# Dense feed-forward block: gate and up products with both activation halves in one wide matmul, sums moved to VectorE, and a separate buffer for the last hidden step

A Trainium2 kernel in raw Bass, reviewed for correctness before it was run.

## The reference

~~~python
import jax, jax.numpy as jnp
from jax import lax
import numpy as np
D_MODEL = 1024
BATCH = 1
SEQ = 256
DEPTH = 2
HEAD_DIM = 64
SB_HEADS = (3 * D_MODEL) // (8 * HEAD_DIM)
FOX_HEADS = (3 * D_MODEL) // (8 * HEAD_DIM)
SB_DIM = SB_HEADS * HEAD_DIM
FOX_DIM = FOX_HEADS * HEAD_DIM
POOL_WINDOWS = (2, 4, 8, 16)
POOL_DIM = D_MODEL // 4
POOL_GROUP = POOL_DIM // len(POOL_WINDOWS)
MIX_DIM = SB_DIM + FOX_DIM + POOL_DIM
SPLIT_POINTS = [SB_DIM, 2 * SB_DIM, 3 * SB_DIM,
                3 * SB_DIM + FOX_DIM, 3 * SB_DIM + 2 * FOX_DIM, 3 * SB_DIM + 3 * FOX_DIM,
                3 * SB_DIM + 3 * FOX_DIM + FOX_HEADS]
C_IN = 3 * SB_DIM + 3 * FOX_DIM + FOX_HEADS + POOL_DIM
Q_BLOCK = 128
MEM_LEN = 256
XA_HEADS = 4
XA_HEAD_DIM = D_MODEL // XA_HEADS
D_FF = ((8 * D_MODEL // 3 + 255) // 256) * 256
N_EXPERTS = 8
TOP_K = 2
MOE_BLOCK = 256
N_DENSE = (DEPTH + 1) // 2
N_MOE = DEPTH // 2
EPS = 1e-6
kernel_name = 'hymba_sb_fox_pool_moe_trunk'
def rmsnorm(x, g):
    xf = x.astype(jnp.float32)
    y = xf * lax.rsqrt(jnp.mean(xf * xf, axis=-1, keepdims=True) + EPS)
    return (y * g.astype(jnp.float32)).astype(x.dtype)
def _heads(t, n):
    b, s, _ = t.shape
    return t.reshape(b, s, n, HEAD_DIM).transpose(0, 2, 1, 3)
def _merge_blocks(o):
    nb, b, h, q, dh = o.shape
    return o.transpose(1, 0, 3, 2, 4).reshape(b, nb * q, h * dh)
def stick_breaking_attention(q, k, v):
    _, _, s_len, dh = q.shape
    scale = dh ** -0.5
    s_idx = jnp.arange(s_len)
    def block(i):
        t0 = i * Q_BLOCK
        qb = lax.dynamic_slice_in_dim(q, t0, Q_BLOCK, axis=2)
        z = jnp.einsum('bhqd,bhsd->bhqs', qb, k).astype(jnp.float32) * scale
        t_idx = t0 + jnp.arange(Q_BLOCK)
        mask = s_idx[None, :] < t_idx[:, None]
        log_beta = jax.nn.log_sigmoid(z)
        log_keep = jnp.where(mask, log_beta - z, 0.0)
        later = lax.cumsum(log_keep, axis=3, reverse=True) - log_keep
        w = jnp.where(mask, jnp.exp(log_beta + later), 0.0)
        return jnp.einsum('bhqs,bhsd->bhqd', w.astype(v.dtype), v)
    return _merge_blocks(lax.map(block, jnp.arange(s_len // Q_BLOCK)))
def forgetting_attention(q, k, v, log_f_cum):
    _, _, s_len, dh = q.shape
    scale = dh ** -0.5
    s_idx = jnp.arange(s_len)
    def block(i):
        t0 = i * Q_BLOCK
        qb = lax.dynamic_slice_in_dim(q, t0, Q_BLOCK, axis=2)
        cq = lax.dynamic_slice_in_dim(log_f_cum, t0, Q_BLOCK, axis=2)
        logits = (jnp.einsum('bhqd,bhsd->bhqs', qb, k).astype(jnp.float32) * scale
                  + cq[..., :, None] - log_f_cum[..., None, :])
        t_idx = t0 + jnp.arange(Q_BLOCK)
        mask = s_idx[None, :] <= t_idx[:, None]
        p = jax.nn.softmax(jnp.where(mask, logits, -jnp.inf), axis=-1)
        return jnp.einsum('bhqs,bhsd->bhqd', p.astype(v.dtype), v)
    return _merge_blocks(lax.map(block, jnp.arange(s_len // Q_BLOCK)))
def multiscale_pool(u, pool_w, pool_scale):
    _, s_len, _ = u.shape
    pos = jnp.arange(s_len)
    outs = []
    for g, win in enumerate(POOL_WINDOWS):
        ug = u[..., g * POOL_GROUP:(g + 1) * POOL_GROUP].astype(jnp.float32)
        cs = jnp.cumsum(ug, axis=1)
        cs_prev = jnp.pad(cs, ((0, 0), (win, 0), (0, 0)))[:, :s_len]
        count = jnp.minimum(pos + 1, win).astype(jnp.float32)[None, :, None]
        r = ((cs - cs_prev) / count - ug).astype(u.dtype)
        outs.append(r @ pool_w[g])
    return jnp.concatenate(outs, axis=-1) * pool_scale
def hybrid_mixer(hn, w_in, b_forget, pool_w, pool_scale, w_out):
    proj = hn @ w_in
    sq, sk, sv, fq, fk, fv, f_logit, u = jnp.split(proj, SPLIT_POINTS, axis=-1)
    sb = stick_breaking_attention(_heads(sq, SB_HEADS), _heads(sk, SB_HEADS), _heads(sv, SB_HEADS))
    log_f = jax.nn.log_sigmoid((f_logit + b_forget).astype(jnp.float32))
    log_f_cum = jnp.cumsum(log_f, axis=1).transpose(0, 2, 1)
    fox = forgetting_attention(_heads(fq, FOX_HEADS), _heads(fk, FOX_HEADS), _heads(fv, FOX_HEADS), log_f_cum)
    pool = multiscale_pool(u, pool_w, pool_scale)
    return jnp.concatenate([sb, fox, pool], axis=-1) @ w_out
def memory_cross_attention(hn, mn, wq, wkv, wo):
    b, s_len, _ = hn.shape
    m_len = mn.shape[1]
    q = (hn @ wq).reshape(b, s_len, XA_HEADS, XA_HEAD_DIM)
    k, v = jnp.split(mn @ wkv, 2, axis=-1)
    k = k.reshape(b, m_len, XA_HEADS, XA_HEAD_DIM)
    v = v.reshape(b, m_len, XA_HEADS, XA_HEAD_DIM)
    logits = jnp.einsum('bqhd,bmhd->bhqm', q, k).astype(jnp.float32) * (XA_HEAD_DIM ** -0.5)
    p = jax.nn.softmax(logits, axis=-1)
    o = jnp.einsum('bhqm,bmhd->bqhd', p.astype(v.dtype), v).reshape(b, s_len, D_MODEL)
    return o @ wo
def swiglu(h, w_gate, w_up, w_down):
    return (jax.nn.silu(h @ w_gate) * (h @ w_up)) @ w_down
def moe_swiglu(h, router_w, w_gate, w_up, w_down):
    b, s_len, d = h.shape
    xf = h.reshape(-1, d)
    n_tok = xf.shape[0]
    n_pairs = n_tok * TOP_K
    logits = (xf @ router_w).astype(jnp.float32)
    top_val, top_idx = lax.top_k(logits, TOP_K)
    gates = jax.nn.softmax(top_val, axis=-1)
    e_flat = top_idx.reshape(-1)
    tok_flat = jnp.repeat(jnp.arange(n_tok), TOP_K)
    g_flat = gates.reshape(-1)
    order = jnp.argsort(e_flat)
    e_s, tok_s, g_s = e_flat[order], tok_flat[order], g_flat[order]
    counts = jnp.bincount(e_flat, length=N_EXPERTS)
    padded = ((counts + MOE_BLOCK - 1) // MOE_BLOCK) * MOE_BLOCK
    start = jnp.cumsum(counts) - counts
    pend = jnp.cumsum(padded)
    pstart = pend - padded
    dest = pstart[e_s] + (jnp.arange(n_pairs) - start[e_s])
    n_blocks = -(-n_pairs // MOE_BLOCK) + N_EXPERTS
    n_rows = n_blocks * MOE_BLOCK
    buf_tok = jnp.zeros((n_rows,), jnp.int32).at[dest].set(tok_s.astype(jnp.int32))
    buf_g = jnp.zeros((n_rows,), jnp.float32).at[dest].set(g_s)
    blk_e = jnp.clip(jnp.searchsorted(pend, jnp.arange(n_blocks) * MOE_BLOCK, side='right'), 0, N_EXPERTS - 1)
    xs = xf[buf_tok].reshape(n_blocks, MOE_BLOCK, d)
    def expert_block(args):
        xb, e = args
        return swiglu(xb, w_gate[e], w_up[e], w_down[e])
    ys = lax.map(expert_block, (xs, blk_e)).reshape(n_rows, d)
    ys = ys * buf_g[:, None].astype(ys.dtype)
    out = jnp.zeros((n_tok, d), h.dtype).at[buf_tok].add(ys)
    return out.reshape(b, s_len, d)
def setup_inputs(seed: int = 0) -> dict:
    key = jax.random.key(seed)
    ks = jax.random.split(key, 26)
    f32 = jnp.float32
    def nrm(k, shape, fan_in):
        return jax.random.normal(k, shape, f32) * (fan_in ** -0.5)
    def gain(k, shape):
        return 1.0 + 0.05 * jax.random.normal(k, shape, f32)
    return {
        'x': jax.random.normal(ks[0], (BATCH, SEQ, D_MODEL), f32),
        'mem': jax.random.normal(ks[1], (BATCH, MEM_LEN, D_MODEL), f32),
        'mix_norm_pre': gain(ks[2], (DEPTH, D_MODEL)),
        'mix_norm_post': gain(ks[3], (DEPTH, D_MODEL)),
        'w_in': nrm(ks[4], (DEPTH, D_MODEL, C_IN), D_MODEL),
        'b_forget': 2.0 + 0.5 * jax.random.normal(ks[5], (DEPTH, FOX_HEADS), f32),
        'pool_w': nrm(ks[6], (DEPTH, len(POOL_WINDOWS), POOL_GROUP, POOL_GROUP), POOL_GROUP),
        'pool_scale': 1.0 + 0.1 * jax.random.normal(ks[7], (DEPTH, POOL_DIM), f32),
        'w_out': nrm(ks[8], (DEPTH, MIX_DIM, D_MODEL), MIX_DIM),
        'xa_norm_pre': gain(ks[9], (DEPTH, D_MODEL)),
        'xa_norm_post': gain(ks[10], (DEPTH, D_MODEL)),
        'mem_norm': gain(ks[11], (DEPTH, D_MODEL)),
        'xa_wq': nrm(ks[12], (DEPTH, D_MODEL, D_MODEL), D_MODEL),
        'xa_wkv': nrm(ks[13], (DEPTH, D_MODEL, 2 * D_MODEL), D_MODEL),
        'xa_wo': nrm(ks[14], (DEPTH, D_MODEL, D_MODEL), D_MODEL),
        'ffn_norm_pre': gain(ks[15], (DEPTH, D_MODEL)),
        'ffn_norm_post': gain(ks[16], (DEPTH, D_MODEL)),
        'dense_w_gate': nrm(ks[17], (N_DENSE, D_MODEL, D_FF), D_MODEL),
        'dense_w_up': nrm(ks[18], (N_DENSE, D_MODEL, D_FF), D_MODEL),
        'dense_w_down': nrm(ks[19], (N_DENSE, D_FF, D_MODEL), D_FF),
        'router_w': nrm(ks[20], (N_MOE, D_MODEL, N_EXPERTS), D_MODEL),
        'moe_w_gate': nrm(ks[21], (N_MOE, N_EXPERTS, D_MODEL, D_FF), D_MODEL),
        'moe_w_up': nrm(ks[22], (N_MOE, N_EXPERTS, D_MODEL, D_FF), D_MODEL),
        'moe_w_down': nrm(ks[23], (N_MOE, N_EXPERTS, D_FF, D_MODEL), D_FF),
    }
def reference(x, mem, mix_norm_pre, mix_norm_post, w_in, b_forget, pool_w, pool_scale, w_out,
              xa_norm_pre, xa_norm_post, mem_norm, xa_wq, xa_wkv, xa_wo,
              ffn_norm_pre, ffn_norm_post, dense_w_gate, dense_w_up, dense_w_down,
              router_w, moe_w_gate, moe_w_up, moe_w_down):
    h = x
    for i in range(DEPTH):
        a = hybrid_mixer(rmsnorm(h, mix_norm_pre[i]), w_in[i], b_forget[i], pool_w[i], pool_scale[i], w_out[i])
        h = h + rmsnorm(a, mix_norm_post[i])
        c = memory_cross_attention(rmsnorm(h, xa_norm_pre[i]), rmsnorm(mem, mem_norm[i]),
                                   xa_wq[i], xa_wkv[i], xa_wo[i])
        h = h + rmsnorm(c, xa_norm_post[i])
        hn = rmsnorm(h, ffn_norm_pre[i])
        j = i // 2
        if i % 2 == 0:
            f = swiglu(hn, dense_w_gate[j], dense_w_up[j], dense_w_down[j])
        else:
            f = moe_swiglu(hn, router_w[j], moe_w_gate[j], moe_w_up[j], moe_w_down[j])
        h = h + rmsnorm(f, ffn_norm_post[i])
    return h
_drawn_inputs = setup_inputs
def setup_inputs(seed=0):
    import zlib
    import numpy as np
    out = dict(_drawn_inputs(seed))
    spreads = {}
    factors = {}
    for name, (base, spread) in spreads.items():
        noise = np.random.default_rng([zlib.crc32(name.encode()), seed]).standard_normal(out[name].shape)
        drawn = base * np.exp(spread * noise) if base else spread * noise
        out[name] = __import__('jax').numpy.asarray(drawn.astype(out[name].dtype))
    for name, factor in factors.items():
        out[name] = (out[name] * factor).astype(out[name].dtype)
    return out
~~~

## The kernel before

This version passed the check below.

Parts that the change does not touch are left out, as marked.

~~~python
from contextlib import ExitStack, nullcontext
import numpy as np
import concourse.bass as bass
from concourse import mybir
ALU = mybir.AluOpType
ACT = mybir.ActivationFunctionType
AX_X = mybir.AxisListType.X
F32 = mybir.dt.float32
F32R = mybir.dt.float32r
I32 = mybir.dt.int32
U32 = mybir.dt.uint32
P = 128
D = 1024
SEQ = 256
DEPTH = 2
KT = D // P
TT = SEQ // P
HD = 64
HEADS = 6
MIX = HEADS * HD
PAIRS = HEADS // 2
XH = 4
XHD = D // XH
FF = 2816
FFC = 256
STEPS = FF // FFC
FPS = FFC // P
EXPERTS = 8
WINDOWS = (2, 4, 8, 16)
PAD = WINDOWS[-1]
SMALL_DMAS = 2 + DEPTH * len(WINDOWS)
HALF = 512
BANKS = 8
LOW = -1.0e30
TRI = P + SEQ
RAW = 6
SPLIT = 3
PIECE = KT * FFC
PIECE_DMAS = 1
NORMS = 7
PIECES = 30
MIXER = 3 * STEPS
HALF_BLOCK = P // 2
WIDE = 2 * FFC
WIDE_STEPS = 6
GROUPS = 4
STRAIGHT = {0: 3, 5: 3}
WIDE_SLOTS = {3: P + P // 4, 4: SEQ}
MOST = {1: HALF_BLOCK, 2: P, **WIDE_SLOTS}
TAKEN = 2 * FF // P
FILLED = TAKEN - 2 * WIDE_STEPS
STAGES = [("mixT", 4), ("u", 2), ("f", 1), ("fqk", 6), ("sqk", 6), ("pool", 2), ("v", 6), ("out", 8),
          ("memT", 4), ("xk", 8), ("xv", 8), ("xaT", 4), ("xq", 8), ("xo", 8), ("ffT", 4)]
COUNT = dict(STAGES)
TURNED_BEFORE = {("out", 6): "memT", ("xv", 2): "xaT"}
ORDER = [(name, i) for name, count in STAGES if name not in TURNED_BEFORE.values() for i in range(count)]
# ... lines 57 to 59 left out
SPLIT_STAGES = ("mixT", "pool", "memT", "xaT", "ffT")
MIXED_IN_ORDER = [k for k in range(KT) if k % PAIRS < PAIRS - 1 or k >= 2 * PAIRS] + [PAIRS - 1, 2 * PAIRS - 1]
PIECE_STAGES = ("u", "fqk", "sqk", "v", "out", "xk", "xv", "xq", "xo")
PIECE_TILES = [(name, i) for name in PIECE_STAGES for i in range(0, COUNT[name], 2)]
assert len(PIECE_TILES) == PIECES
PER_LAYER = len(ORDER)
NORMED = ("out", "xo")
# ... lines 67 to 73 left out
MOVER = movers()
C_IDENT, C_EPS, C_FIRST = 0, 128, 132
C_TRI, C_NEG, C_ONES = 132, 260, 388
C_STRICT, C_MIN, C_CAUSAL = 644, 1028, 1412
C_IOTA, C_INV, C_TWICE, C_FOLD, C_END = 1796, 2052, 2564, 2692, 2820
G_MIX, G_XA, G_MEM, G_FF, G_POOL, G_ROWS = 0, 16, 32, 48, 64, 68
GAIN_OF = {"mixT": G_MIX, "xaT": G_XA, "memT": G_MEM, "ffT": G_FF}
C_MOE = (DEPTH - 1) * (PIECES + MIXER) + PIECES
TOTAL = C_MOE + MIXER * EXPERTS
# ... lines 83 to 145 left out
def build(nc, a, out, consts_dram):
    with ExitStack() as ctx:
        def sb(name, shape, dt=F32):
            return ctx.enter_context(nc.sbuf_tensor(name, shape, dt))
        def sem(name):
            return ctx.enter_context(nc.semaphore(name))
        banks = ctx.enter_context(nc.psum_tensor("banks", [P, BANKS, HALF], F32))
# ... lines 153 to 169 left out
        with ExitStack() as before_experts:
            xn = before_experts.enter_context(nc.sbuf_tensor("xn", [P, TT, D], F32))
            phase = before_experts.enter_context(nc.sbuf_tensor("phase", [P, 9 * D], F32))
# ... lines 173 to 178 left out
        ident = cst[:, C_IDENT:C_IDENT + P]
        neg_tri = cst[:, C_TRI:C_TRI + P]
        neg_ones = cst[:, C_NEG:C_NEG + P]
        ones = cst[:, C_ONES:C_ONES + SEQ]
        strict = cst[:, C_STRICT:C_STRICT + TRI]
        low_min = cst[:, C_MIN:C_MIN + TRI]
        causal = cst[:, C_CAUSAL:C_CAUSAL + TRI]
        iota = cst[:, C_IOTA:C_IOTA + SEQ]
        inv_count = cst[:, C_INV:C_INV + 2 * SEQ].rearrange("p (c t) -> p c t", c=2)
        twice = cst[:, C_TWICE:C_TWICE + P]
        fold_plain = cst[:, C_FOLD:C_FOLD + P]
        eps = cst[:, C_EPS:C_EPS + 1]
        def low_rows(half, columns):
            return (eT, eT_low)[half][:, 0:columns // P, P:2 * P]
        def in_blocks(t):
            return t.rearrange("p (g n) -> p g n", n=P)
        def view(t, at, *dims):
            n = int(np.prod(dims))
            flat = t[:, at:at + n]
            if len(dims) == 1:
                return flat
            if len(dims) == 2:
                return flat.rearrange("p (a b) -> p a b", a=dims[0])
            return flat.rearrange("p (a b c) -> p a b c", a=dims[0], b=dims[1])
        def plain(t):
# ... lines 204 to 210 left out
        fox_pT = view(phase, 5376, 2, TRI)
        sb_l = view(phase, 6144, 2, TRI)
        sb_keep = view(phase, 6912, 2, TRI)
        sb_w = view(phase, 7680, 2, TRI)
        forget = view(phase, 8448, 3, SEQ)
        mem_n = view(phase, 0, TT, D)
        xkT = view(phase, 0, KT, SEQ)
        xval = view(phase, 2048, TT, D)
        xqT = view(phase, 4096, KT, SEQ)
        x_p = view(phase, 6144, 2, TT * SEQ)
        x_pT = view(phase, 7168, 2, TT * SEQ)
        silu_g = view(phase, 2048, 2, FFC)
        hidden = view(phase, 2560, 2, FFC)
        y_sb = view(after_heads, 0, 2, D)
        inner = view(after_heads, 2048, 2, WIDE)
        place_g = view(after_heads, 3072, TT, SEQ)
        spread = view(after_heads, 3584, 2, SEQ)
        gpre = after_heads[:, 0:D]
        xT = view(after_heads, D, KT, SEQ)
        eT_high = eT[:, :, :]
        gpost = phase[:, 8192:9216]
        flat_xn = xn[:, :, :].rearrange("p t d -> p (t d)")
        fox_q = view(flat_xn, 0, HEADS, SEQ)
        fox_k = view(phase, 0, HEADS, SEQ)
        flat_res = res[:, :, :].rearrange("p t d -> p (t d)")
# ... lines 236 to 294 left out
        forget_log = sem("forget_log")
        decay_set = sem("decay_set")
        decay_ready = sem("decay_ready")
        pool_ready = sem("pool_ready")
        fox_scored, fox_masked, fox_exp, fox_prob, fox_turned, fox_pt, fox_out, fox_high, fox_mix = (
            sem(f"fox_{n}") for n in ("scored", "masked", "exp", "prob", "turned", "pt", "out", "high", "mix"))
        sb_scored, sb_soft, sb_kept, sb_summed, sb_logw, sb_wt, sb_out, sb_high, sb_mix = (
            sem(f"sb_{n}") for n in ("scored", "soft", "kept", "summed", "logw", "wt", "out", "high", "mix"))
        xa_scored, xa_max, xa_exp, xa_prob, xa_turned, xa_pt, xa_out, xa_high, xa_mix = (
            sem(f"xa_{n}") for n in ("scored", "max", "exp", "prob", "turned", "pt", "out", "high", "mix"))
        mixed = sem("mixed")
        silu_ready = sem("silu_ready")
        hidden_ready = sem("hidden_ready")
        hidden_turned = sem("hidden_turned")
        hT_half, hT_ready = sem("hT_half"), sem("hT_ready")
        gpre_in, router_ready = sem("gpre_in"), sem("router_ready")
        row_gained, row_high, row_low = sem("row_gained"), sem("row_high"), sem("row_low")
        rows_out = sem("rows_out")
        gate_whole, up_whole = sem("gate_whole"), sem("up_whole")
        y_act, y_dve = sem("y_act"), sem("y_dve")
        logits_full = sem("logits_full")
        gap_ready, gap_exp = sem("gap_ready"), sem("gap_exp")
        chosen_ready = sem("chosen_ready")
        rank_full, rank_ready = sem("rank_full"), sem("rank_ready")
        block_full, block_taken = sem("block_full"), sem("block_taken")
# ... lines 320 to 336 left out
        def first_piece(layer):
            return layer * (PIECES + MIXER)
        def before_mixer(layer):
            return PIECES * (layer + 1)
        def wait_used(eng, layer, c, r):
            start = first_piece(layer)
            p = c - start - SPLIT
            if p < 0:
                if layer:
                    eng.wait_ge(mixed, layer * MIXER + p + 1)
                return
            if p < PIECES:
                stage, i = PIECE_TILES[p]
                eng.wait_ge(tile_full, tile(layer, stage, i + 1) + 1)
            if p >= PIECES or not isinstance(r, int) or r:
                eng.wait_ge(mixed, r * RAW + (c - SPLIT - before_mixer(layer) + 1))
        def weights(at, *dims):
            return view(w_high[:, at, :], 0, *dims), view(w_low[:, at, :], 0, *dims)
        def parts_before(layer, stage):
# ... lines 356 to 396 left out
        def wait_mixed(eng, c):
            eng.wait_ge(mixed, MIXER + (c - c_moe + 1))
        def step_at(e, s):
            return STEPS + WIDE_STEPS * e + s
# ... lines 401 to 593 left out
        def _(act):
# ... lines 595 to 601 left out
            def split(layer, c, r=0):
                wait_used(act, layer, c, r)
                act.wait_ge(raw_in[c % RAW], (r + c // RAW + 1) * (16 * PIECE_DMAS))
                move(w_high[:, c % SPLIT, :], raw[:, c % RAW, :]).then_inc(high_ready, 1)
            def inverse_rms(n, t, sums, bias):
                at = slice(2 * n + t, 2 * n + t + 1)
# ... lines 608 to 648 left out
            def memory(layer):
                act.wait_ge(mem_in, 16 * (layer + 1))
                for t in range(TT):
                    rms(norm(layer, 0) + 1, t, mem_n)
            def take_all(layer, stage, start=0, stop=BANKS, last_split=True):
                for i in range(start, min(stop, COUNT[stage])):
                    if (stage, i) in TURNED_BEFORE:
# ... lines 656 to 703 left out
                for i in range(1, XH + 2):
                    if 2 <= i < XH:
                        cross_front(layer, i)
                    if i <= XH:
                        j, n = i - 1, XH * layer + i - 1
                        act.wait_ge(xa_turned, n + 1)
                        move(x_pT[:, j % 2, :], cross_bank(layer, 2 + j % 2)).then_inc(xa_pt, 1)
                    if i >= 2:
                        j, n = i - 2, XH * layer + i - 2
                        act.wait_ge(xa_out, n + 1)
                        move(mix_high[:, 2 * j:2 * j + 2, :].rearrange("p a b -> p (a b)"),
                             cross_bank(layer, 4 + j % 2)).then_inc(xa_high, 1)
            def take_hidden(c, r, n, first=False):
                act.wait_ge(hidden_ready, n + 1)
                if not first:
                    act.wait_ge(mixed, r * RAW + (c + 3 - before_mixer(0)))
                move(hT_high, hidden).then_inc(hT_half, 1)
            def silu(c, r, n, blocks):
                act.wait_ge(mixed, r * RAW + (c + 1 - before_mixer(0)))
                act.activation(silu_g.rearrange("p b f -> p (b f)")[:, 0:blocks * FFC], banks[:, 4, 0:blocks * FFC],
                               ACT.Silu).then_inc(silu_ready, 1)
            def step(layer, c, r, n, blocks, ahead=(0, 1, 2)):
                def split_next(i):
                    if i in ahead:
                        split(layer, c + i + SPLIT, r)
                split_next(0)
                silu(c, r, n, blocks)
                split_next(1)
                take_hidden(c, r, n, 2 not in ahead)
                split_next(2)
            def square_output(layer, c):
                for t in range(TT):
                    if t == 0:
                        act.wait_ge(y_half, 1)
                    else:
                        act.wait_ge(mixed, c + 1 - before_mixer(layer))
                    for hh in range(2):
                        if hh:
                            act.wait_ge(y_taken, 2 * t + 1)
                        rms_part(norm(layer, 5), t, hh, 2, banks[:, 2 * t + hh, :])
            def dense(layer, c):
                step(layer, c, 0, 0, 2, (0, 1))
                step(layer, c + 2, 0, 1, 2)
                with act.Fori(0, (STEPS - 3) // 2) as k:
                    for j in range(2):
                        step(layer, c + 5 + 3 * j, k, k * 2 + (2 + j), 2)
                step(layer, c + MIXER - 4, 0, STEPS - 1, 2)
                act.preload_act_table_set("natural_log_exp_and_others")
                square_output(layer, c + MIXER - 1)
            def take_gathered(e, tokens, columns, at):
                def some(groups):
                    for d in columns:
                        act.wait_ge(gathered, KT * e + d + 1)
                        dst = rows[:, e % 2, d * 2 * SEQ:(d + 1) * 2 * SEQ]
                        dst = dst.rearrange("p (s h) -> p h s" if groups == 1 else "p (h s) -> p h s", h=2)
                        src = banks[:, at(d), :].rearrange("p (h s) -> p h s", h=2)
                        some_slots = slice(0, groups * HALF_BLOCK)
                        move(dst[:, :, some_slots], src[:, :, some_slots]).then_inc(x_ready, 1)
                with act.If(tokens < HALF_BLOCK + 1):
# ... lines 763 to 765 left out
            def ahead(c):
                c += SPLIT
                if c < c_moe + MIXER * EXPERTS:
                    wait_mixed(act, c - SPLIT)
                    act.wait_ge(raw_in[c % RAW], (c // RAW + 1) * (16 * PIECE_DMAS))
                    move(w_high[:, c % SPLIT, :], raw[:, c % RAW, :]).then_inc(high_ready, 1)
            def wide_expert(e, groups):
                slots = slice(0, WIDE_SLOTS[groups])
                following = counts["act"][e + 1] if e + 1 < EXPERTS else None
                def take_silu(s):
                    act.wait_ge(block_taken, taken_at(e, 0, s, blocks_of(s) - 1))
                    whole = silu_wide[:, 0:blocks_of(s), slots]
                    act.activation(whole, whole, ACT.Silu).then_inc(silu_ready, 1)
                def take_hidden(s):
                    act.wait_ge(hidden_ready, step_at(e, s) + 1)
                    if s:
                        wait_mixed(act, piece(e, "down", s - 1, 1 if of_step(s) == 2 else 0))
                    parts = slice(0, blocks_of(s))
                    move(eT_high[:, parts, slots], silu_wide[:, parts, slots]).then_inc(hT_half, 1)
                act.nop().then_inc(rows_out, 2 * WIDE_STEPS)
                for s in range(WIDE_STEPS):
# ... lines 787 to 803 left out
            def expert(e, groups):
# ... lines 805 to 813 left out
                def take_silu(s):
# ... lines 815 to 819 left out
                    act.activation(inner[:, 0:blocks, 0:width(s)], banks[:, at:at + blocks, 0:width(s)],
                                   ACT.Silu).then_inc(silu_ready, 1)
                def take_turned(s):
                    act.wait_ge(hidden_turned, step_at(e, s) + 1)
                    src = turned_of(s, blocks)
                    move(eT_high[:, 0:2 * of_step(s), 0:blocks * P], src).then_inc(hT_half, 1)
                def take_spread(at):
                    act.wait_ge(spread_full, e + 1)
# ... lines 828 to 952 left out
        def _(dve):
# ... lines 954 to 966 left out
            def give_gain(dst, src, at):
                return dve.tensor_tensor(dst, src, gpost[:, at], ALU.mult)
            def add_to_rows(t, rows, inv):
                dve.scalar_tensor_tensor(out=h_res[:, t, :], in0=rows, scalar=inv, in1=h_res[:, t, :], op0=ALU.mult,
                                         op1=ALU.add).then_inc(h_ready, 1)
            def move(out_, in_, scale=1.0):
                return dve.tensor_scalar(out_, in_, scale, None, ALU.mult)
            def low(out_, in_, high, gain=None):
                if gain is None:
                    return dve.tensor_tensor(out_, in_, plain(high), ALU.subtract)
                return dve.scalar_tensor_tensor(out=out_, in0=in_, scalar=gain, in1=plain(high), op0=ALU.mult,
                                                op1=ALU.subtract)
            def split(layer, c, r=0):
                dve.wait_ge(high_ready, r * RAW + (c + 1))
                low(w_low[:, c % SPLIT, :], raw[:, c % RAW, :], w_high[:, c % SPLIT, :]).then_inc(low_ready, 1)
            def take(layer, stage, i):
                n = tile(layer, stage, i)
# ... lines 984 to 988 left out
                elif stage in NORMED:
# ... lines 990 to 992 left out
                    dve.wait_ge(part_squared, parts_before(layer, stage) + i + 1)
                    give_gain(res[:, t, at], banks[:, n % BANKS, 0:FFC], at).then_inc(tile_dve, 1)
                    if i >= COUNT[stage] - TT:
                        dve.wait_ge(tile_dve, MOVER[:n + 1].count(1))
# ... lines 997 to 1000 left out
            def memory(layer):
                for t in range(TT):
                    normed(norm(layer, 0) + 1, t, mem_n, mem_n).then_inc(mem_ready, 1)
            def take_all(layer, stage, start=0, stop=BANKS, last_split=True):
                for i in range(start, min(stop, COUNT[stage])):
                    if (stage, i) in TURNED_BEFORE:
# ... lines 1007 to 1028 left out
            def head_front(layer, i):
# ... lines 1030 to 1037 left out
                dve.tensor_scalar(fox_nmax[:, i % 2, :], fox_max[:, i % 2, :], -1.0, None,
                                  ALU.mult).then_inc(fox_masked, 1)
                dve.wait_ge(sb_soft, n + 1)
                chain(dve.scalar_tensor_tensor(out=sb_keep[:, i % 2, :], in0=head_bank(layer, 2 + i % 3)[:, 0:TRI], scalar=0.0,
                                               in1=sb_l[:, i % 2, :], op0=ALU.max, op1=ALU.add))
                dve.tensor_tensor(sb_keep[:, i % 2, :], sb_keep[:, i % 2, :], strict, ALU.mult).then_inc(sb_kept, 1)
                dve.wait_ge(fox_exp, n + 1)
                chain(dve.reciprocal(fox_inv[:, i % 2, :], fox_sum[:, i % 2, :]))
# ... lines 1046 to 1049 left out
            def heads(layer):
                for i in range(1, HEADS + 2):
# ... lines 1052 to 1060 left out
                    if i >= 2 and i % 2 == 1:
                        pair = (i - 3) // 2
                        dve.wait_ge(sb_high, PAIRS * layer + pair + 1)
                        low(mix_low[:, pair, :], head_bank(layer, 7)[:, 0:SEQ], mix_high[:, pair, :]).then_inc(sb_mix, 1)
                        dve.wait_ge(fox_high, PAIRS * layer + pair + 1)
                        low(mix_low[:, PAIRS + pair, :], head_bank(layer, 6)[:, 0:SEQ],
                            mix_high[:, PAIRS + pair, :]).then_inc(fox_mix, 1)
            def cross_front(layer, i):
                n = XH * layer + i
                dve.wait_ge(xa_scored, n + 1)
                chain(dve.tensor_reduce(x_max[:, i % 2, :], cross_bank(layer, i % 2).rearrange("p (t m) -> p t m", t=TT),
                                        AX_X, ALU.max))
                dve.tensor_scalar(x_nmax[:, i % 2, :], x_max[:, i % 2, :], -1.0, None, ALU.mult).then_inc(xa_max, 1)
                dve.wait_ge(xa_exp, n + 1)
                chain(dve.reciprocal(x_inv[:, i % 2, :], x_sum[:, i % 2, :]))
                for t in range(TT):
                    cols = slice(t * SEQ, t * SEQ + SEQ)
                    ins = dve.tensor_scalar(x_p[:, i % 2, cols], x_p[:, i % 2, cols], x_inv[:, i % 2, t:t + 1],
                                            None, ALU.mult)
                ins.then_inc(xa_prob, 1)
            def xa_heads(layer):
                for i in range(2, XH + 2):
                    if i < XH:
                        cross_front(layer, i)
                    j, n = i - 2, XH * layer + i - 2
                    dve.wait_ge(xa_high, n + 1)
                    both = slice(2 * j, 2 * j + 2)
                    low(mix_low[:, both, :].rearrange("p a b -> p (a b)"), cross_bank(layer, 4 + j % 2),
                        mix_high[:, both, :].rearrange("p a b -> p (a b)")).then_inc(xa_mix, 1)
            def product(c, r, n, blocks):
                dve.wait_ge(silu_ready, n + 1)
                dve.wait_ge(mixed, r * RAW + (c + 2 - before_mixer(0)))
                if not isinstance(n, int) or n:
                    dve.wait_ge(hT_ready, n)
                cols = slice(0, blocks * FFC)
                dve.tensor_tensor(hidden.rearrange("p b f -> p (b f)")[:, cols],
                                  silu_g.rearrange("p b f -> p (b f)")[:, cols],
                                  banks[:, 5, cols], ALU.mult).then_inc(hidden_ready, 1)
            def take_hidden(n):
                dve.wait_ge(hT_half, n + 1)
                low(hT_low, hidden, hT_high).then_inc(hT_ready, 1)
            def step(layer, c, r, n, blocks, ahead=(0, 1, 2)):
                def split_next(i):
                    if i in ahead:
                        split(layer, c + i + SPLIT, r)
                split_next(0)
                product(c, r, n, blocks)
                split_next(1)
                take_hidden(n)
                split_next(2)
            def take_output(layer, c):
                dve.wait_ge(gpost_in, 16 * (3 * layer + 3))
                before = parts_before(layer, "y")
                for t in range(TT):
                    if t == 0:
                        dve.wait_ge(y_half, 1)
                    else:
                        dve.wait_ge(mixed, c + 1 - before_mixer(layer))
                    for hh in (1, 0):
                        at = slice(hh * HALF, (hh + 1) * HALF)
                        if hh == 0:
                            dve.wait_ge(part_squared, before + 2 * t + 1)
                        give_gain(res[:, t, at], banks[:, 2 * t + hh, :], at).then_inc(y_taken, 1)
                    dve.wait_ge(y_taken, 2 * t + 2)
                    add_to_rows(t, res[:, t, :], inv_rms(norm(layer, 5), t))
            def find_places(e):
                for t in range(TT):
                    dve.tensor_scalar(place[:, t, :], iota, rank[:, t, e:e + 1], chosen[:, t, e:e + 1],
                                      ALU.is_equal, ALU.mult).then_inc(place_ready, 1)
            def dense(layer, c):
                step(layer, c, 0, 0, 2, (0, 1))
                step(layer, c + 2, 0, 1, 2)
                with dve.Fori(0, (STEPS - 3) // 2) as k:
                    for j in range(2):
                        step(layer, c + 5 + 3 * j, k, k * 2 + (2 + j), 2)
                step(layer, c + MIXER - 4, 0, STEPS - 1, 2)
                take_output(layer, c + MIXER - 1)
            def ahead(c):
                c += SPLIT
                if c < c_moe + MIXER * EXPERTS:
                    dve.wait_ge(high_ready, c + 1)
                    low(w_low[:, c % SPLIT, :], raw[:, c % RAW, :], w_high[:, c % SPLIT, :]).then_inc(low_ready, 1)
            def add_share(e, i):
                t, hh = i // 2, i % 2
                dve.wait_ge(sum_full, e * 4 + (i + 1))
                dst = res[:, t, hh * HALF:(hh + 1) * HALF]
                if e == 0:
                    move(dst, banks[:, i, :]).then_inc(sum_added, 1)
                else:
                    dve.tensor_tensor(dst, banks[:, i, :], dst, ALU.add).then_inc(sum_added, 1)
            def wide_expert(e, groups):
                n = WIDE_SLOTS[groups]
                slots = slice(0, n)
                def sums(kind, half, s, dst):
                    for j in range(blocks_of(s)):
# ... lines 1156 to 1160 left out
                        dve.tensor_reduce(dst[:, j, slots], banks[:, at, 0:2 * n].rearrange("p (h s) -> p s h", h=2), AX_X,
                                          ALU.add).then_inc(block_taken, 1)
                def multiply(s):
                    dve.wait_ge(silu_ready, step_at(e, s) + 1)
                    dve.wait_ge(block_taken, taken_at(e, 1, s, blocks_of(s) - 1))
                    whole = silu_wide[:, 0:blocks_of(s), slots]
                    dve.tensor_tensor(whole, whole, sums_up[:, 0:blocks_of(s), slots], ALU.mult).then_inc(hidden_ready, 1)
                def take_hidden(s):
                    dve.wait_ge(hT_half, step_at(e, s) + 1)
                    parts = slice(0, blocks_of(s))
                    if groups == 4:
                        low(eT_low[:, parts, slots], silu_wide[:, parts, slots], eT_high[:, parts, slots]).then_inc(hT_ready, 1)
                        return
                    first, rest = slice(0, P), slice(P, n)
                    low(eT_low[:, parts, first], silu_wide[:, parts, first], eT_high[:, parts, first])
                    low(eT_high[:, parts, P + HALF_BLOCK:n + HALF_BLOCK], silu_wide[:, parts, rest],
                        eT_high[:, parts, rest]).then_inc(hT_ready, 1)
                for s in range(WIDE_STEPS):
                    dve.wait_ge(hT_ready, step_at(e, s))
                    sums("gate", 0, s, silu_wide)
                    for i in range(of_step(s)):
# ... lines 1182 to 1200 left out
            def expert(e, groups):
# ... lines 1202 to 1204 left out
                def multiply(s):
                    dve.wait_ge(silu_ready, step_at(e, s) + 1)
                    if stacked:
                        dve.wait_ge(up_whole, WIDE_STEPS * e + s + 1)
                    else:
                        wait_mixed(dve, piece(e, "up", s, of_step(s) - 1))
                    both, at = inner[:, 0:blocks, 0:width(s)], bank_of(1, s, 0, blocks)
                    dve.tensor_tensor(both, both, banks[:, at:at + blocks, 0:width(s)], ALU.mult).then_inc(hidden_ready, 1)
                def take_turned(s):
                    dve.wait_ge(hT_half, step_at(e, s) + 1)
                    src, parts = turned_of(s, blocks), slice(0, 2 * of_step(s))
                    for b in range(blocks):
# ... lines 1217 to 1220 left out
                        else:
                            cols = slice(b * P, (b + 1) * P)
                            ins = low(eT_low[:, parts, cols], src[:, :, cols], eT_high[:, parts, cols])
                    ins.then_inc(hT_ready, 1)
                for s in range(WIDE_STEPS):
                    two = of_step(s) == 2
# ... lines 1227 to 1399 left out
        def _(pe):
# ... lines 1401 to 1420 left out
            def turn_stage(layer, stage, src, ready, count):
                for t in range(TT):
                    pe.wait_ge(ready, count - TT + t + 1)
                    for i in range(COUNT[stage]):
# ... lines 1425 to 1429 left out
                        if t == TT - 1:
                            ins.then_inc(tile_full, 1)
            def pieces(layer, stage, tokens=None, x=x_parts, turned=None, of=None):
                for i in range(COUNT[stage]) if of is None else of:
                    if (stage, i) == ("out", 6):
# ... lines 1435 to 1459 left out
            def head_front(layer, i):
# ... lines 1461 to 1464 left out
                pe.matmul(b[:, SEQ:TRI], sk[:, P:SEQ], sq[:, P:SEQ], start=False, stop=False,
                          skip_group_check=True).then_inc(sb_scored, 1)
                b = head_bank(layer, i % 2)
                if i >= 2:
# ... lines 1469 to 1473 left out
            def heads(layer):
                for i in range(1, HEADS + 2):
                    if 2 <= i < HEADS:
                        head_front(layer, i)
                    if i <= HEADS:
# ... lines 1479 to 1484 left out
                        pe.matmul(b[:, SEQ:TRI], neg_tri, keep[:, SEQ:TRI], start=False, stop=True,
                                  skip_group_check=True).then_inc(sb_summed, 1)
                        pe.wait_ge(fox_prob, n + 1)
                        if j >= 1:
# ... lines 1489 to 1495 left out
                    if i >= 2:
                        j, n = i - 2, HEADS * layer + i - 2
                        out_rows, pairs = own_rows(j), PAIRS * layer + j // 2
                        for kind, b, wt, ready, moved, done in ((0, 7, sb_w, sb_wt, sb_mix, sb_out),
# ... lines 1500 to 1506 left out
                            pe.matmul(o[:, P:SEQ], v1, wt[:, j % 2, SEQ:TRI], start=False, stop=True,
                                      skip_group_check=True).then_inc(done, 1)
            def cross_front(layer, i):
                n = XH * layer + i
# ... lines 1511 to 1537 left out
                        if j >= 2:
                            pe.wait_ge(xa_mix, n - 1)
                        for d in range(2):
                            for m in range(TT):
                                ins = pe.matmul(cross_bank(layer, 4 + j % 2)[:, d * SEQ:(d + 1) * SEQ],
                                                xval[:, m, (2 * j + d) * P:(2 * j + d + 1) * P],
                                                x_pT[:, j % 2, m * SEQ:(m + 1) * SEQ],
                                                start=(m == 0), stop=(m == TT - 1))
                        ins.then_inc(xa_out, 1)
            def wait_parts(c):
                pe.wait_ge(high_ready, c + 1)
                pe.wait_ge(low_ready, c + 1)
            def gate_or_up(c, at, half, turned=None, before=None):
                if before is not None:
                    pe.wait_ge((silu_ready, hidden_ready)[half], before)
                wait_parts(c)
                wt = weights(at, KT, FFC)
                for j in range(FPS):
                    for k in range(KT):
                        if turned is not None and j == 0:
                            wait_turned(turned, "ffT", k)
                        ins = product(banks[:, 4 + half, j * SEQ:(j + 1) * SEQ], parts(wt, every, k, slice(j * P, (j + 1) * P)),
                                      parts(x_parts, every, k, every), k == 0, k == KT - 1)
                ins.then_inc(mixed, 1)
            def down(c, at, n, begin=False, halves=False):
                wait_parts(c)
                pe.wait_ge(hT_ready, n + 1)
                wt = weights(at, FPS, D)
                for b in range(TT):
                    for hh in range(2):
                        for j in range(FPS):
                            ins = product(banks[:, 2 * b + hh, :],
                                          parts((hT_high[:, :, :], hT_low[:, :, :]), every, j, slice(b * P, (b + 1) * P)),
                                          parts(wt, every, j, slice(hh * HALF, (hh + 1) * HALF)),
                                          begin and j == 0, True)
                    if halves and b == 0:
                        ins.then_inc(y_half, 1)
                ins.then_inc(mixed, 1)
            def step(c, at, n, begin=False):
                gate_or_up(c, at, 0, before=n)
                gate_or_up(c + 1, (at + 1) % SPLIT, 1, before=n)
                down(c + 2, (at + 2) % SPLIT, n - 1, begin)
            def gather(e, columns, at):
                pe.wait_ge(place_ready, TT * (e + 1))
                for d in columns:
# ... lines 1583 to 1586 left out
                    ins.then_inc(gathered, 1)
            def share(e, halves):
                pe.wait_ge(spread_ready, e + 1)
                pe.wait_ge(y_act, e + 1)
                pe.wait_ge(y_dve, e + 1)
                def add(blocks):
                    for i in halves:
                        t, hh = i // 2, i % 2
# ... lines 1595 to 1602 left out
            def expert(e, groups):
# ... lines 1604 to 1612 left out
                def columns(kind, half, s):
                    per = KT // of_step(s)
                    for i in range(of_step(s)):
# ... lines 1616 to 1618 left out
                        for b in range(blocks):
                            for k in range(per):
                                ins = product(banks[:, bank_of(half, s, b, blocks), 0:width(s)], rows_of(b, i * per + k),
                                              parts(wt, every, k, every), i == 0 and k == 0,
                                              i == of_step(s) - 1 and k == per - 1, stacked(b))
                        ins.then_inc(mixed, 1)
                def whole(half, s):
                    done = (gate_whole, up_whole)[half]
                    if not stacked(blocks - 1):
                        return pe.nop().then_inc(done, 1)
                    pe.wait_ge(rows_out, 2 * (WIDE_STEPS * e + s) + half + 1)
                    pe.matmul(in_blocks(banks[:, bank_of(half, s, blocks - 1, blocks), 0:width(s)]), fold[:, :],
                              low_rows(half, width(s)), start=False, stop=True, skip_group_check=True).then_inc(done, 1)
                def turn(s):
                    pe.wait_ge(hidden_ready, step_at(e, s) + 1)
                    dst = turned_of(s, blocks)
                    for b in range(blocks):
# ... lines 1636 to 1639 left out
                def outputs(s, of=None, parts_of=None):
                    of = range(blocks) if of is None else of
                    pe.wait_ge(hT_ready, step_at(e, s) + 1)
                    if e and s == 0:
                        pe.wait_ge(sum_added, 4 * e)
                    for i in range(of_step(s)) if parts_of is None else parts_of:
# ... lines 1646 to 1656 left out
                        if b == blocks - 1:
                            ins.then_inc(mixed, 1)
                def scatter(at):
                    pe.wait_ge(place_g_ready, TT * (e + 1))
# ... lines 1661 to 1670 left out
                def wide_columns(kind, half, s):
                    n = WIDE_SLOTS[groups]
                    per = KT // of_step(s)
                    for i in range(of_step(s)):
# ... lines 1675 to 1677 left out
                        for j in range(blocks_of(s)):
# ... lines 1679 to 1692 left out
                            if i == of_step(s) - 1 and j < blocks_of(s) - 1:
                                ins.then_inc(block_full, 1)
                        ins.then_inc(mixed, 1)
                def wide_expert():
                    pe.nop().then_inc(gate_whole, WIDE_STEPS)
# ... lines 1698 to 1843 left out
_INS = ["x", "mem", "mix_norm_post", "pool_w", "xa_norm_post", "ffn_norm_pre", "ffn_norm_post"]
def kernel(**inputs):
# ... lines 1846 to 1850 left out
    for name, arr in {**{name: given[name] for name in _INS}, **lay_out(given)}.items():
        arr = np.ascontiguousarray(arr)
        arrays[f"in_{name}_dram"] = arr
        aps[name] = nc.dram_tensor(f"in_{name}_dram", arr.shape, mybir.dt.from_np(arr.dtype), kind="ExternalInput").ap()
    table = constants()
    arrays["in_constants_dram"] = table
    consts = nc.dram_tensor("in_constants_dram", table.shape, F32, kind="ExternalInput").ap()
    out = nc.dram_tensor("out_0_dram", (1, SEQ, D), F32, kind="ExternalOutput").ap()
# ... lines 1859 to 1862 left out
~~~

## The change

The dense SwiGLU now multiplies the high weight part by the high and low activation parts in one 512-column matmul. It adds the low-weight product into the first 256 columns, so each (weight block, k) pair needs two matmuls instead of three. Gate takes banks 4 and 5 and up takes banks 6 and 7; VectorE folds the two halves into `silu_g` and `hidden`, and ScalarE applies Silu in place. The banks are handed back by `gate_summed` and `up_summed`, before Silu and the product have run. The last step writes its hidden parts to `hT_last`, so it need not wait for the preceding `down`.

~~~diff
--- before.py
+++ after.py
@@ -187,8 +187,11 @@
         inv_count = cst[:, C_INV:C_INV + 2 * SEQ].rearrange("p (c t) -> p c t", c=2)
         twice = cst[:, C_TWICE:C_TWICE + P]
         fold_plain = cst[:, C_FOLD:C_FOLD + P]
         eps = cst[:, C_EPS:C_EPS + 1]
+        hT_last = (eT_low[:, 0:FPS, :], eT_low[:, FPS:2 * FPS, :])
+        def both_parts(half):
+            return banks[:, 4 + 2 * half:6 + 2 * half, :].rearrange("p b (h s) -> p b s h", h=2)
         def low_rows(half, columns):
             return (eT, eT_low)[half][:, 0:columns // P, P:2 * P]
         def in_blocks(t):
             return t.rearrange("p (g n) -> p g n", n=P)
@@ -219,9 +222,9 @@
         xqT = view(phase, 4096, KT, SEQ)
         x_p = view(phase, 6144, 2, TT * SEQ)
         x_pT = view(phase, 7168, 2, TT * SEQ)
         silu_g = view(phase, 2048, 2, FFC)
-        hidden = view(phase, 2560, 2, FFC)
+        hidden = view(phase, 1536, 2, FFC)
         y_sb = view(after_heads, 0, 2, D)
         inner = view(after_heads, 2048, 2, WIDE)
         place_g = view(after_heads, 3072, TT, SEQ)
         spread = view(after_heads, 3584, 2, SEQ)
@@ -303,8 +306,9 @@
         xa_scored, xa_max, xa_exp, xa_prob, xa_turned, xa_pt, xa_out, xa_high, xa_mix = (
             sem(f"xa_{n}") for n in ("scored", "max", "exp", "prob", "turned", "pt", "out", "high", "mix"))
         mixed = sem("mixed")
         silu_ready = sem("silu_ready")
+        gate_summed, up_summed = sem("gate_summed"), sem("up_summed")
         hidden_ready = sem("hidden_ready")
         hidden_turned = sem("hidden_turned")
         hT_half, hT_ready = sem("hT_half"), sem("hT_ready")
         gpre_in, router_ready = sem("gpre_in"), sem("router_ready")
@@ -712,25 +716,30 @@
                         j, n = i - 2, XH * layer + i - 2
                         act.wait_ge(xa_out, n + 1)
                         move(mix_high[:, 2 * j:2 * j + 2, :].rearrange("p a b -> p (a b)"),
                              cross_bank(layer, 4 + j % 2)).then_inc(xa_high, 1)
-            def take_hidden(c, r, n, first=False):
+            def take_hidden(c, r, n, first=False, last=False):
                 act.wait_ge(hidden_ready, n + 1)
+                if last:
+                    move(hT_last[0], hidden).then_inc(hT_half, 1)
+                    return
                 if not first:
                     act.wait_ge(mixed, r * RAW + (c + 3 - before_mixer(0)))
                 move(hT_high, hidden).then_inc(hT_half, 1)
-            def silu(c, r, n, blocks):
-                act.wait_ge(mixed, r * RAW + (c + 1 - before_mixer(0)))
-                act.activation(silu_g.rearrange("p b f -> p (b f)")[:, 0:blocks * FFC], banks[:, 4, 0:blocks * FFC],
-                               ACT.Silu).then_inc(silu_ready, 1)
-            def step(layer, c, r, n, blocks, ahead=(0, 1, 2)):
+            def silu(n):
+                act.wait_ge(gate_summed, n + 1)
+                act.activation(silu_g, silu_g, ACT.Silu).then_inc(silu_ready, 1)
+            def step(layer, c, r, n, ahead=(0, 1, 2), last=False):
                 def split_next(i):
                     if i in ahead:
                         split(layer, c + i + SPLIT, r)
                 split_next(0)
-                silu(c, r, n, blocks)
+                silu(n)
+                if last:
+                    take_hidden(c, r, n, last=True)
                 split_next(1)
-                take_hidden(c, r, n, 2 not in ahead)
+                if not last:
+                    take_hidden(c, r, n, 2 not in ahead)
                 split_next(2)
             def square_output(layer, c):
                 for t in range(TT):
                     if t == 0:
@@ -741,14 +750,14 @@
                         if hh:
                             act.wait_ge(y_taken, 2 * t + 1)
                         rms_part(norm(layer, 5), t, hh, 2, banks[:, 2 * t + hh, :])
             def dense(layer, c):
-                step(layer, c, 0, 0, 2, (0, 1))
-                step(layer, c + 2, 0, 1, 2)
+                step(layer, c, 0, 0, (0, 1))
+                step(layer, c + 2, 0, 1)
                 with act.Fori(0, (STEPS - 3) // 2) as k:
                     for j in range(2):
-                        step(layer, c + 5 + 3 * j, k, k * 2 + (2 + j), 2)
-                step(layer, c + MIXER - 4, 0, STEPS - 1, 2)
+                        step(layer, c + 5 + 3 * j, k, k * 2 + (2 + j))
+                step(layer, c + MIXER - 4, 0, STEPS - 1, last=True)
                 act.preload_act_table_set("natural_log_exp_and_others")
                 square_output(layer, c + MIXER - 1)
             def take_gathered(e, tokens, columns, at):
                 def some(groups):
@@ -1086,28 +1095,34 @@
                     dve.wait_ge(xa_high, n + 1)
                     both = slice(2 * j, 2 * j + 2)
                     low(mix_low[:, both, :].rearrange("p a b -> p (a b)"), cross_bank(layer, 4 + j % 2),
                         mix_high[:, both, :].rearrange("p a b -> p (a b)")).then_inc(xa_mix, 1)
-            def product(c, r, n, blocks):
+            def sum_parts(half, c, r, dst, done):
+                dve.wait_ge(mixed, r * RAW + (c + 1 + half - before_mixer(0)))
+                dve.tensor_reduce(dst, both_parts(half), AX_X, ALU.add).then_inc(done, 1)
+            def product(n):
                 dve.wait_ge(silu_ready, n + 1)
-                dve.wait_ge(mixed, r * RAW + (c + 2 - before_mixer(0)))
-                if not isinstance(n, int) or n:
-                    dve.wait_ge(hT_ready, n)
-                cols = slice(0, blocks * FFC)
-                dve.tensor_tensor(hidden.rearrange("p b f -> p (b f)")[:, cols],
-                                  silu_g.rearrange("p b f -> p (b f)")[:, cols],
-                                  banks[:, 5, cols], ALU.mult).then_inc(hidden_ready, 1)
-            def take_hidden(n):
+                dve.wait_ge(up_summed, n + 1)
+                dve.tensor_tensor(hidden, silu_g, hidden, ALU.mult).then_inc(hidden_ready, 1)
+            def take_hidden(n, last=False):
                 dve.wait_ge(hT_half, n + 1)
-                low(hT_low, hidden, hT_high).then_inc(hT_ready, 1)
-            def step(layer, c, r, n, blocks, ahead=(0, 1, 2)):
+                high, dst = hT_last if last else (hT_high, hT_low)
+                low(dst, hidden, high).then_inc(hT_ready, 1)
+            def step(layer, c, r, n, ahead=(0, 1, 2), last=False):
                 def split_next(i):
                     if i in ahead:
                         split(layer, c + i + SPLIT, r)
+                if not isinstance(n, int) or n:
+                    dve.wait_ge(hT_ready, n)
+                sum_parts(0, c, r, silu_g, gate_summed)
                 split_next(0)
-                product(c, r, n, blocks)
+                sum_parts(1, c, r, hidden, up_summed)
+                product(n)
+                if last:
+                    take_hidden(n, True)
                 split_next(1)
-                take_hidden(n)
+                if not last:
+                    take_hidden(n)
                 split_next(2)
             def take_output(layer, c):
                 dve.wait_ge(gpost_in, 16 * (3 * layer + 3))
                 before = parts_before(layer, "y")
@@ -1127,14 +1142,14 @@
                 for t in range(TT):
                     dve.tensor_scalar(place[:, t, :], iota, rank[:, t, e:e + 1], chosen[:, t, e:e + 1],
                                       ALU.is_equal, ALU.mult).then_inc(place_ready, 1)
             def dense(layer, c):
-                step(layer, c, 0, 0, 2, (0, 1))
-                step(layer, c + 2, 0, 1, 2)
+                step(layer, c, 0, 0, (0, 1))
+                step(layer, c + 2, 0, 1)
                 with dve.Fori(0, (STEPS - 3) // 2) as k:
                     for j in range(2):
-                        step(layer, c + 5 + 3 * j, k, k * 2 + (2 + j), 2)
-                step(layer, c + MIXER - 4, 0, STEPS - 1, 2)
+                        step(layer, c + 5 + 3 * j, k, k * 2 + (2 + j))
+                step(layer, c + MIXER - 4, 0, STEPS - 1, last=True)
                 take_output(layer, c + MIXER - 1)
             def ahead(c):
                 c += SPLIT
                 if c < c_moe + MIXER * EXPERTS:
@@ -1546,19 +1561,23 @@
                         ins.then_inc(xa_out, 1)
             def wait_parts(c):
                 pe.wait_ge(high_ready, c + 1)
                 pe.wait_ge(low_ready, c + 1)
+            x_both = rows[:, 0, :].rearrange("p (h k s) -> p k h s", h=2, k=KT)
             def gate_or_up(c, at, half, turned=None, before=None):
                 if before is not None:
-                    pe.wait_ge((silu_ready, hidden_ready)[half], before)
+                    pe.wait_ge((gate_summed, up_summed)[half], before)
                 wait_parts(c)
-                wt = weights(at, KT, FFC)
+                w_h, w_l = weights(at, KT, FFC)
                 for j in range(FPS):
+                    dst, cols = banks[:, 4 + 2 * half + j, :], slice(j * P, (j + 1) * P)
                     for k in range(KT):
                         if turned is not None and j == 0:
                             wait_turned(turned, "ffT", k)
-                        ins = product(banks[:, 4 + half, j * SEQ:(j + 1) * SEQ], parts(wt, every, k, slice(j * P, (j + 1) * P)),
-                                      parts(x_parts, every, k, every), k == 0, k == KT - 1)
+                        pe.matmul(dst.rearrange("p (h s) -> p h s", h=2), w_h[:, k, cols], x_both[:, k, :, :],
+                                  start=(k == 0), stop=False, skip_group_check=True)
+                        ins = pe.matmul(dst[:, 0:SEQ], w_l[:, k, cols], x_high[:, k, :], start=False, stop=(k == KT - 1),
+                                        skip_group_check=True)
                 ins.then_inc(mixed, 1)
             def down(c, at, n, begin=False, halves=False):
                 wait_parts(c)
                 pe.wait_ge(hT_ready, n + 1)
@@ -1566,9 +1585,9 @@
                 for b in range(TT):
                     for hh in range(2):
                         for j in range(FPS):
                             ins = product(banks[:, 2 * b + hh, :],
-                                          parts((hT_high[:, :, :], hT_low[:, :, :]), every, j, slice(b * P, (b + 1) * P)),
+                                          parts(hT_last if halves else (hT_high, hT_low), every, j, slice(b * P, (b + 1) * P)),
                                           parts(wt, every, j, slice(hh * HALF, (hh + 1) * HALF)),
                                           begin and j == 0, True)
                     if halves and b == 0:
                         ins.then_inc(y_half, 1)
~~~

## The check

The check is the build for the chip, then a run in the instruction-level simulator with its race detector on. The run must end, and the outputs must be finite and agree with the reference within bounds. The ways it can end:

A. it passes
B. a data race: two accesses to the same memory (SBUF, PSUM or DRAM) that nothing orders, a PSUM bank conflict among them
C. a semaphore race: a wait that different increments can meet, or an increment or clear that is not ordered with a wait and can change what the wait sees
D. deadlock or hang: instructions wait on each other for ever, whether the build finds the cycle, the simulator stops, or the run times out
E. NaN or inf turns up in an output or on the way
F. wrong values: finite, but they differ from the reference by more than the check allows
G. a read of memory that was never written or still holds another tile's data, or an access out of bounds
H. the build refuses the kernel: no space, an operand or instruction that the hardware rules do not allow, or a check of the builder such as low-precision accumulation
I. the chip stops the program with an error

## The review, before the run

**Arithmetic and PSUM flags.** For each `j`, `dst` is one whole bank. The `start=(k == 0)` matmul writes all 512 columns. The `w_l` matmul then accumulates into `dst[:, 0:SEQ]` with `start=False`. The Trainium skill's PSUM page says a first matmul clears the bits of the whole bank; here it also rewrites the whole bank, so nothing stale remains. Halves 0 and 1 hold `w_h·x_high + w_l·x_high` and `w_h·x_low`, and their sum is the usual three-term split product. Columns 256:512 never see `stop=True`, but both calls pass `skip_group_check=True`, and the head scores already hand over an open group this way.

**Shapes.** `both_parts(half)` is [128, 2, 256, 2], reduced over its last dim into [128, 2, 256]. That matches `silu_g` and `hidden` because `FFC == SEQ == 256`. The read spans two banks, which trn2 allows. `x_both` needs `x_high` and `x_low` to be the two 2048-column halves of `rows[:, 0, :]`. The row length of 8·512 = 4096 agrees; the definitions themselves are not shown.

**Bank reuse.** PE at step n waits `gate_summed >= n` before banks 4-5 and `up_summed >= n` before banks 6-7. Each increment sits on the reduce that reads the pair. `down` uses only banks 0-3. At step 0, bank 4 is touched first, as before. Banks 5-7 come only after the `j == 0` loop has called `wait_turned` for every k, so the ffT tiles are drained. Layer 1 reuses banks 4-7 after the output norm, which follows the last reduce.

**`mixed` counts.** Gate of the first step is c = 30 and needs 1; up needs 2. `c + 1 + half - before_mixer(0)` gives exactly these. The last step is c = 30 + 29, needing 30 and 31. One loop trip is two steps, six pieces, equal to `RAW`.

**`silu_g`.** DVE writes it, ACT rewrites it after `gate_summed >= n + 1`, and DVE reads it after `silu_ready >= n + 1`. The next overwrite follows `wait_ge(hT_ready, n)`, so the old product has completed.

**`hidden`.** The reduce-to-product dependency inside VectorE is closed by `up_summed >= n + 1`; the Trainium skill's VectorE page says program order alone would not suffice. ACT's read ends at `hT_half`, and DVE's own read ends at `hT_ready`, both before the next `sum_parts`. The new columns 1536:2048 lie in dead `xkT`. PE finished reading it before `mixed` reached 2. Layer 1's `mem_n` cannot be loaded there during dense, because `fox_k` must use columns 0:1536 first.

**Totals.** `silu_ready`, `hidden_ready`, `hT_half` and `hT_ready` each still gain 11 in dense, so `step_at` is unchanged. Each new semaphore has one incrementing engine.

**Deadlock.** In a normal step both engines keep the order split 0, split 1, take_hidden, split 2. In the last step both put take_hidden before split 1. PE's last gate, up and down of step 9 need pieces 29-31, counted from the start of dense, which step 9 already split. The final down needs piece 32 from split 0, plus `hT_ready >= 11`. `silu(10)` needs only gate 10 and DVE's earlier work. No cycle appears.

**Least trusted: `hT_last`.** ACT deliberately skips the `mixed` wait here, so `eT_low` must not overlap `hT_high`, `hT_low` or live `hidden`. Those definitions are not shown. Taking both halves from `eT_low`, together with moving `hidden`, suggests the aliases were considered. An overlap with `silu_g` would be harmless, since `hidden_ready` follows its last read. PE's read waits `hT_ready`, and `halves` selects `hT_last` only in the final `down`. One residual risk is ScalarE's square scratch after `y_half`, which must lie outside `eT_low` while PE's second half still reads it.

**Build.** Two more semaphores and two more register-valued waits in each step of the VectorE loop look affordable. The dtype of `rows` must match the weights; the expert code already multiplies the two.

Chances: A 73, B 10, C 2, D 3, E 1, F 4, G 2, H 4, I 1.

Forecast: A

## The result

The version passed the check. It also gave the right result on a Trainium2 chip.

## Which parts matter

Each of these was run through the same check:

- the change without its part at lines 1550 to 1570 (from `def gate_or_up(c, at, half, turned=None, before=None):`) of the kernel before: failed with a data race ("PsumBankConflict: PSUM bank conflict (core 0): DVE READ(banks) and the earlier PE WRITE(banks) both use PSUM bank 5, partitions 0-31, and nothing orders them: the earlier instruction is PE instruction #1729 and engine DVE is only synchronized with PE instructions through #1710. Two engines may not access one 2048-byte PSUM bank within the same 32-partition quadrant at the same time, reads included and whether or not their bytes overlap (here partitions 0-127 on PE and 0-127 on DVE): the bank is one single-ported RAM per partition and the hardware does no")

## Why

The review found no fault, and the version passed. The riskiest places hold for these reasons.

**Banks 4 to 7.** `both_parts(half)` reads two whole banks: 4 and 5 for gate, 6 and 7 for up. PE writes the same pairs through `dst`, which is `banks[:, 4 + 2 * half + j, :]`. VectorE may start on the gate pair once `mixed` counts the gate piece (`c + 1 + half - before_mixer(0)`), while PE may already be on up. This is safe only because up no longer touches bank 5.

The run with lines 1550 to 1570 left out decides this. There PE still wrote gate to bank 4 and up to bank 5, while VectorE already reduced pairs. The detector named "PSUM bank 5", a "DVE READ(banks)" and an "earlier PE WRITE(banks)", with "nothing orders them". A writer and a reader that disagree on the bank map can therefore conflict. In that run PE's older waits on `silu_ready` and `hidden_ready`, which are met no earlier than the new ones, did not prevent it.

**Handing banks back.** Before step n, PE waits `gate_summed >= n` for banks 4 and 5 and `up_summed >= n` for 6 and 7. Each increment sits on the reduce that reads the pair. After that reduce nobody needs the bank, because Silu and the product work in SBUF. At step 1, waiting on a count one lower would leave PE's writes unordered with the reads of step 0 (not run). From step 2 on, PE is also held by `low_ready`, because VectorE splits the gate and up pieces of those steps after the matching reduces.

**Accumulation.** At `k == 0` the 512-column matmul starts the bank and writes all of it. Every `w_l` matmul has `start=False` and lands in `dst[:, 0:SEQ]`. By the Trainium skill's PSUM page, a start on the `w_l` matmul would clear the bits of the whole bank. The next k would then overwrite the high-by-low half instead of adding to it (not run).

**`silu_g` and `hidden`.** VectorE fills `silu_g`, ScalarE rewrites it after `gate_summed >= n + 1`, and VectorE reads it after `silu_ready >= n + 1`. The product also waits `up_summed >= n + 1`, which orders VectorE's own write of `hidden` before its read. `dve.wait_ge(hT_ready, n)` at the head of the step keeps the next reduces behind the last read of both buffers.

**Counts.** Gate pieces are 30, 32, 35 and so on to 59, so the waits run 1, 3, 6 and so on to 30. Up needs one more each time. One trip of the loop is two steps and six pieces, which matches `r * RAW` with `RAW = 6`.

**Order at the end.** In the last step both engines run split 0, then take_hidden, then split 1. The `down` of step 9 uses piece 61, which step 9 split. Piece 62, for the final `down`, comes from split 0 of step 10 after gate 10. Nothing waits backwards.

**Not settled.** The part left out also holds the line of `down` that picks `hT_last`, but that run stopped at bank 5 and says nothing about it. No run isolates `hT_last`, the move of `hidden` to column 1536 or the new `gate_summed` waits. The passing run shows only that, together with the code left out, they raised no race and gave values within bounds.

## On a chip

The version gave the right result on a Trainium2 chip, so the two-bank reduces and the 512-column products work there. That report does not cover other timings: the Trainium skill's PSUM page says colliding reads can return wrong data near the edge of the overlap even without an error. Freedom from collisions therefore rests on the bank map and waits in the code and on the race detector.

## The review in hindsight

The forecast A was right. The deciding step was the bank reuse paragraph. It matched PE's `gate_summed >= n` "before banks 4-5" and `up_summed >= n` "before banks 6-7" to increments on "the reduce that reads the pair". The run with the PE part left out failed on bank 5, which confirms that this bank map carries the change. The `mixed` counts, worked with real piece numbers, and the order of splits in the last step closed the hang and stale-read suspicions.

One statement was firmer than the printed lines allow: that `halves` selects `hT_last` "only in the final `down`". The call is among the lines left out. The single `y_half` wait of 1 on both reading engines makes it likely, and the pass agrees. The review rightly named `hT_last` as the least trusted place. No run above tests it alone.

## What to carry to other kernels

When a reader starts to take in more PSUM banks, list the banks each engine touches per step, and check that the producer moved at the same time. The run with one side left out failed with a bank conflict. When a bank is handed back earlier, put the increment on the last instruction that reads it and count it against the wait for the first, middle and last trip. When two matmuls of different width share a bank in one accumulation group, let only the first one start the group: the Trainium skill's PSUM page says a start clears the bits of the whole bank.
